# A change to a kernel

A Trainium2 kernel in Tile. Each change is traced through the code before it is run; then its result is given, and at the end why.

## The inputs

From the reference program:

~~~python
D_MODEL = 1024
BATCH = 1
SEQ = 512
DEPTH = 1
ATT_HEADS = 16
ATT_KV_HEADS = 2
ATT_HEAD_DIM = 64
WINDOW = 128
ATT_BLOCK = 128
SSD_EXPAND = 2
SSD_D_INNER = SSD_EXPAND * D_MODEL
SSD_HEAD_DIM = 64
SSD_HEADS = SSD_D_INNER // SSD_HEAD_DIM
SSD_GROUPS = 4
SSD_STATE = 128
SSD_CONV = 4
SSD_CHUNK = 128
FFN_HIDDEN = -(-8 * D_MODEL // (3 * 256)) * 256
LN_EPS = 1e-5
RMS_EPS = 1e-5
DEEPNORM_ALPHA = (2 * DEPTH) ** 0.25
DEEPNORM_BETA = (8 * DEPTH) ** -0.25
Q_DIM = ATT_HEADS * ATT_HEAD_DIM
KV_DIM = ATT_KV_HEADS * ATT_HEAD_DIM
BC_DIM = SSD_GROUPS * SSD_STATE
CONV_DIM = SSD_D_INNER + 2 * BC_DIM
IN_SIZES = (Q_DIM, KV_DIM, KV_DIM, SSD_D_INNER, SSD_D_INNER, BC_DIM, BC_DIM, SSD_HEADS, 2 * D_MODEL)
IN_DIM = sum(IN_SIZES)
kernel_name = 'hybrid_ssd_swa_sink_alibi_deepnorm'
~~~

The reference program's inputs, by name, type and shape:

~~~text
x: float32 [1, 512, 1024]
ln_in_g: float32 [1024]
ln_in_b: float32 [1024]
w_in: float32 [1, 1024, 8480]
conv_w: float32 [1, 4, 3072]
conv_b: float32 [1, 3072]
dt_bias: float32 [1, 32]
a_log: float32 [1, 32]
d_skip: float32 [1, 32]
ssd_norm_w: float32 [1, 2048]
att_sinks: float32 [1, 16]
w_ssd_out: float32 [1, 2048, 1024]
w_att_out: float32 [1, 1024, 1024]
w_mix_out: float32 [1, 1024, 1024]
ln_mix_g: float32 [1, 1024]
ln_mix_b: float32 [1, 1024]
w_ffn_gate: float32 [1, 1024, 2816]
w_ffn_up: float32 [1, 1024, 2816]
w_ffn_down: float32 [1, 2816, 1024]
ln_ffn_g: float32 [1, 1024]
ln_ffn_b: float32 [1, 1024]
~~~

## The kernel

This version passes the check below.

~~~python
from contextlib import ExitStack
from functools import partial
import numpy as np
import concourse.bass as bass
import concourse.tile as tile
from concourse import mybir
from concourse.masks import make_identity
from concourse._compat import with_exitstack
F32 = mybir.dt.float32
F32R = mybir.dt.float32r
I32 = mybir.dt.int32
AF = mybir.ActivationFunctionType
ALU = mybir.AluOpType
AX = mybir.AxisListType
P = 128
S = 512
D = 1024
NT = S // P
KD = D // P
NQ = 8
NG = 4
NH = 32
NF = 22
EPS = 1e-5
ALPHA = 2.0 ** 0.25
BIG = 1e30
LAST = 7
RAW = 4
F_ATT = (2.0, 2.0, 0.5, 5.5, 1.0)
F_SSD = ((6.0, 6.0, 6.0), (6.0, 6.0, 6.0), (6.0, 6.0, 6.0), (5.0, 5.0, 5.0))
F_END = (12.0, 4.0, 8.0)
U_K, U_V, U_Q = 0, 1, 2
U_XBC = 10
U_Z = 34
U_GA = 50
U_GB = 58
U_YB = 66
U_YA = 74
U_MIX = 90
U_FG = 98
U_FU = 120
U_FD = 142
N_UNITS = 164
C_CW = 0
C_CB = 96
C_DS = 120
C_NW = 136
C_DTB = 152
C_LN = 153
N_COLS = 201
@with_exitstack
def kernel_body(
    ctx: ExitStack,
    tc: tile.TileContext,
    x: bass.AP,
    wall: bass.AP,
    wdt: bass.AP,
    pcol: bass.AP,
    a_log: bass.AP,
    sinks: bass.AP,
    ln_in: bass.AP,
    ln_mix: bass.AP,
    ln_ffn: bass.AP,
    out: bass.AP,
):
    nc = tc.nc
    ctx.enter_context(tc.manual_schedule(engines={mybir.EngineType.PE}))
    PSUM = bass.MemoryType.PSUM
    def pool(name, bufs=1, **kw):
        return tc.tile_pool(name=name, bufs=bufs, reuse_waits="tile", **kw)
    def gap(pl, size):
        pl.tile([P, size // 4], F32, name="gap", tag=f"gap{size}")
    const = ctx.enter_context(pool("const"))
    wp = ctx.enter_context(pool("wp"))
    dram = ctx.enter_context(tc.tile_pool(name="dram", bufs=1, space=bass.MemoryType.DRAM))
    ident = const.tile([P, P], F32, name="ident")
    make_identity(nc, ident)
    tri = const.tile([P, P], F32, name="tri")
    nc.gpsimd.memset(tri, 1.0)
    nc.gpsimd.affine_select(
        out=tri, in_=tri, pattern=[[1, P]], compare_op=ALU.is_ge, fill=0.0,
        base=0, channel_multiplier=-1,
    )
    ones = const.tile([P, P], F32, name="ones")
    nc.gpsimd.memset(ones, 1.0)
    ones_r = const.tile([P, P], F32R, name="ones_r")
    nc.scalar.copy(out=ones_r, in_=ones)
    eps_t = const.tile([P, 1], F32, name="eps_t")
    nc.gpsimd.memset(eps_t, EPS)
    pc = const.tile([P, N_COLS], F32, name="pc")
    class Units:
        def __init__(self, order, ahead, slots):
            self.order, self.ahead, self.slots = order, ahead, slots
            self.raws, self.split, self.nload, self.nsplit, self.pos = {}, {}, 0, 0, 0
        def load(self, upto):
            while self.nload < min(upto, len(self.order)):
                w = wp.tile([P, D], F32, name="w_raw", tag="w_raw", bufs=RAW)
                nc.sync.dma_start(out=w, in_=wall[self.order[self.nload]])
                self.raws[self.nload] = w
                self.nload += 1
        def prepare(self, upto, eng=None, copy=None):
            while self.nsplit < min(upto, len(self.order)):
                self.load(self.nsplit + RAW)
                w = self.raws.pop(self.nsplit)
                slot = self.slots(self.nsplit, self.order[self.nsplit])
                if len(slot) == 2:
                    hi, lo = slot
                else:
                    pl, tag, bufs = slot
                    hi = pl.tile([P, D], F32R, name="w_hi", tag=tag + "h", bufs=bufs)
                    lo = pl.tile([P, D], F32R, name="w_lo", tag=tag + "l", bufs=bufs)
                (copy or nc.scalar.copy)(out=hi, in_=w)
                self.last = (eng or nc.vector).tensor_sub(out=lo, in0=w, in1=hi.bitcast(F32))
                self.split[self.nsplit] = (hi, lo)
                self.nsplit += 1
        def next(self, unit, kt=KD, ahead=None):
            assert self.order[self.pos] == unit, (self.pos, self.order[self.pos], unit)
            self.prepare(self.pos + (self.ahead if ahead is None else ahead))
            self.pos += 1
            return tuple(a.rearrange("p (k n) -> p k n", k=kt) for a in self.split.pop(self.pos - 1))
    def mm3(ps, lhs, rhs, start, stop):
        (lh, ll), (rh, rl) = lhs, rhs
        nc.tensor.matmul(ps, lh, rh, start=start, stop=False)
        nc.tensor.matmul(ps, lh, rl, start=False, stop=False)
        nc.tensor.matmul(ps, ll, rh, start=False, stop=stop)
    class Filler:
        def __init__(self):
            self.q, self.done, self.owed = [], set(), 0.0
        def add(self, name, gen):
            self.q.append((name, gen))
        def step(self):
            while self.q:
                name, gen = self.q[0]
                try:
                    next(gen)
                    return True
                except StopIteration:
                    self.q.pop(0)
                    self.done.add(name)
            return False
        def fill(self, us):
            self.owed += us / 0.65
            while self.owed >= 1.0 and self.step():
                self.owed -= 1.0
            self.owed = min(self.owed, 1.0)
        def need(self, name):
            while name not in self.done:
                if not self.step():
                    assert name in self.done, name
                self.owed -= 1.0
    def ln_stats(pl, src, between=None, cuts=(0, 512, 1024)):
        n = len(cuts) - 1
        st = pl.tile([P, 4, 6], F32, name="ln_st", tag="ln_st", bufs=2)[:, 0:n]
        for i in range(n):
            nc.vector.bn_stats(out=st[:, i], in_=src[:, cuts[i]:cuts[i + 1]])
            if i == 0 and between:
                between()
        mv = pl.tile([P, 2], F32, name="ln_mv", tag="ln_mv", bufs=3)
        nc.vector.bn_aggr(out=mv, in_=st)
        rs = pl.tile([P, 1], F32, name="ln_rs", tag="ln_rs", bufs=3)
        nc.scalar.activation(rs, mv[:, 1:2], AF.Sqrt, bias=eps_t, scale=1.0)
        return mv[:, 0:1], rs
    def normalize(src, mean, rs):
        nc.vector.tensor_scalar(
            out=src, in0=src, scalar1=mean, scalar2=rs, op0=ALU.subtract, op1=ALU.mult)
    def affine(src, dst, gb):
        first = nc.gpsimd.tensor_mul(dst, src, gb[:, 0])
        nc.gpsimd.tensor_add(dst, dst, gb[:, 1])
        return first
    def load_gb(gb, ap, eng=nc.sync):
        eng.dma_start(out=gb, in_=ap.unsqueeze(0).broadcast_to([P, 2, D]))
    def transposed_k(pp, f, srcs, k, ln, hi, lo, lo_eng, on_act=False, between=None):
        n = len(srcs) * P
        ps = pp.tile([P, n], F32, name="ps_tr", tag="ax")
        for i, t in enumerate(srcs):
            nc.tensor.transpose(ps[:, i * P:(i + 1) * P], t[:, k * P:(k + 1) * P], ident)
            if between:
                between(i)
        g = pc[:, C_LN + 16 * ln + k:C_LN + 16 * ln + k + 1]
        b = pc[:, C_LN + 16 * ln + 8 + k:C_LN + 16 * ln + 8 + k + 1]
        nc.scalar.activation(hi, ps, AF.Identity, bias=b, scale=g)
        if on_act:
            nc.scalar.activation(f, ps, AF.Identity, bias=b, scale=g)
        else:
            nc.vector.tensor_scalar(out=f, in0=ps, scalar1=g, scalar2=b, op0=ALU.mult, op1=ALU.add)
        return lo_eng.tensor_sub(out=lo, in0=f, in1=hi.bitcast(F32))
    def split_to(hi, lo, src):
        nc.scalar.copy(out=hi, in_=src)
        return nc.vector.tensor_sub(out=lo, in0=src, in1=hi.bitcast(F32))
    h_d = dram.tile([S, D], F32, name="h_d")
    a_d = dram.tile([P, P], F32, name="a_d")
    e_d = dram.tile([P, P], F32, name="e_d")
    def xbc(g):
        return [U_XBC + 16 + g, U_XBC + 20 + g] + [U_XBC + 4 * g + t for t in range(4)]
    x0 = xbc(0)
    order = [U_K, U_V, U_Q, U_Q + 1, U_Q + 2]
    for t in range(3, NQ):
        order += [x0.pop(0), U_Q + t]
    order += x0
    order += [U_GB + f for f in range(KD)]
    order += [U_YB + f for f in range(KD)]
    for g in range(NG):
        if g + 1 < NG:
            order += xbc(g + 1)
        order += [U_Z + 4 * g + t for t in range(4)]
        if g > 0:
            order += [U_YA + 4 * (g - 1) + i for i in range(4)]
    order += [U_GA + f for f in range(KD)] + [U_YA + 12 + i for i in range(4)]
    units = Units(
        order, 3, lambda i, u: (kv_w[:, 2 * i], kv_w[:, 2 * i + 1]) if i < 2 else (wp, "w_", 3))
    p1 = ctx.enter_context(ExitStack())
    ph1 = p1.enter_context(pool("ph1"))
    psA = p1.enter_context(tc.tile_pool(name="psA", bufs=3, space=PSUM, reuse_waits="tile"))
    psX = p1.enter_context(tc.tile_pool(name="psX", bufs=5, space=PSUM, reuse_waits="tile"))
    hT_hi = ph1.tile([P, KD, S], F32R, name="hT_hi")
    hT_lo = ph1.tile([P, KD, S], F32R, name="hT_lo")
    filler = Filler()
    fill, need = filler.fill, filler.need
    def axt(shape, name):
        return psX.tile(shape, F32, name=name, tag="ax")
    def acc_tile(name):
        return psA.tile([P, S], F32, name=name, tag="mm")
    def product(unit, a_hi, a_lo, evac):
        ps = acc_tile("ps_mm")
        hi, lo = units.next(unit)
        for k in range(KD):
            mm3(ps, (hi[:, k], lo[:, k]), (a_hi[:, k], a_lo[:, k]), k == 0, k == KD - 1)
            if k == KD - 1:
                evac(ps)
            yield
    def cols(t):
        return t.rearrange("p (g j c t) -> p g j c t", g=NG, j=2, c=NT)
    dtv = const.tile([P, P], F32, name="dtv")
    dec = const.tile([P, P], F32, name="dec")
    cdec = const.tile([P, P], F32, name="cdec")
    nac = const.tile([P, P], F32, name="nac")
    gap(const, 32)
    def dt_chain(dtr, ps):
        nc.scalar.activation(dtr, ps[0:NH], AF.Identity, bias=pc[0:NH, C_DTB:C_DTB + 1], scale=1.0)
        nc.vector.tensor_add(dtr, dtr, ps[NH:2 * NH])
        yield
        w = ph1.tile([P, 9 * P], F32, name="dt_w", tag="tB")
        xd, ee, ss, s2, pl, dA, acT, eT, ea = (w[:, i * P:(i + 1) * P] for i in range(9))
        ea = ea[:, 0:NH]
        pst = axt([P, NT, NH], "ps_dtT")
        for c in range(NT):
            nc.tensor.transpose(pst[:, c], dtr[:, c * P:(c + 1) * P], ident[0:NH, 0:NH])
        xd5 = cols(xd)
        pst5 = pst.rearrange("p c (g t j) -> p g j c t", g=NG, t=4)
        for g in range(NG):
            nc.vector.tensor_copy(xd5[:, g], pst5[:, g])
        nc.vector.scalar_tensor_tensor(out=ee, in0=xd, scalar=-1.0, in1=xd, op0=ALU.mult, op1=ALU.min)
        first = nc.scalar.activation(ee, ee, AF.Exp)
        nc.vector.tensor_scalar_add(ss, ee, 2.0)
        nc.vector.reciprocal(ss, ss)
        nc.vector.tensor_mul(ss, ss, ee)
        nc.vector.tensor_mul(s2, ss, ss)
        nc.vector.tensor_scalar_mul(pl, s2, 1.0 / 17.0)
        for n in range(7, 0, -1):
            nc.vector.scalar_tensor_tensor(
                out=pl, in0=pl, scalar=1.0 / (2 * n + 1), in1=s2, op0=ALU.add, op1=ALU.mult)
        nc.vector.scalar_tensor_tensor(out=pl, in0=pl, scalar=1.0, in1=ss, op0=ALU.add, op1=ALU.mult)
        nc.vector.tensor_scalar_max(xd, xd, 0.0)
        nc.vector.scalar_tensor_tensor(out=dtv, in0=pl, scalar=2.0, in1=xd, op0=ALU.mult, op1=ALU.add)
        with tc.issue_after(first.ins):
            nc.scalar.activation(ea, al_b, AF.Exp)
        ea5 = ea.rearrange("p (g t j) -> p g j t", g=NG, t=4)
        dA5, dt5 = cols(dA), cols(dtv)
        for g in range(NG):
            for j in range(2):
                nc.vector.scalar_tensor_tensor(
                    out=dA5[:, g, j], in0=dt5[:, g, j], scalar=-1.0,
                    in1=ea5[:, g, j].unsqueeze(1).broadcast_to([P, NT, 4]), op0=ALU.mult, op1=ALU.mult)
        yield
        ps1 = axt([P, P], "ps_ac")
        nc.tensor.matmul(ps1, tri, dA, start=True, stop=True)
        ps2 = axt([P, P], "ps_tot")
        nc.tensor.matmul(ps2, ones, dA, start=True, stop=True)
        ps3 = axt([P, P], "ps_acT")
        nc.tensor.matmul(ps3, dA, tri, start=True, stop=True)
        nc.vector.tensor_scalar_mul(nac, ps1, -1.0)
        nc.scalar.activation(cdec, ps2, AF.Exp)
        nc.vector.tensor_add(dec, ps2, nac)
        nc.scalar.activation(dec, dec, AF.Exp)
        nc.vector.tensor_copy(acT, ps3)
        nc.scalar.activation(eT, ps3, AF.Exp)
        nc.gpsimd.dma_start(out=a_d, in_=acT)
        nc.gpsimd.dma_start(out=e_d, in_=eT)
        yield
    xbc_t = {}
    def g_xbc(g, i):
        if i < 2:
            unit_i = 16 + 4 * i + g
            dst = ph1.tile([P, S], F32, name="bc_f", tag="bc", bufs=4)
        else:
            unit_i = 4 * g + i - 2
            dst = ph1.tile([P, S], F32, name="xs_f", tag="xs", bufs=8)
        xbc_t[g, i] = dst
        def evac(ps):
            acc = ph1.tile([P, S], F32, name="cacc", tag="cacc", bufs=2) if g > 0 else dst
            cw = C_CW + 4 * unit_i
            nc.scalar.activation(
                acc, ps, AF.Identity, bias=pc[:, C_CB + unit_i:C_CB + unit_i + 1], scale=pc[:, cw + 3:cw + 4])
            for d in range(1, 4):
                nc.vector.scalar_tensor_tensor(
                    out=acc[:, d:], in0=ps[:, :S - d], scalar=pc[:, cw + 3 - d:cw + 4 - d],
                    in1=acc[:, d:], op0=ALU.mult, op1=ALU.add)
            if g > 0:
                nc.scalar.activation(dst, acc, AF.Silu)
        yield from product(U_XBC + unit_i, hT_hi, hT_lo, evac)
    at_stack = ExitStack()
    at = at_stack.enter_context(pool("att", side="right"))
    x_sb = at.tile([P, NT, D], F32, name="x_sb", tag="attT_lo")
    kv_w = at.tile([P, 4, D], F32R, name="kv_w", tag="attT_hi")
    wdt_sb = at.tile([P, KD, NH], F32, name="wdt_sb")
    wdt_r = at.tile([P, KD, P], F32R, name="wdt_r")
    wdt_hi, wdt_lo = wdt_r[:, :, 0:NH], wdt_r[:, :, NH:2 * NH]
    nc.gpsimd.memset(wdt_r[:, :, 2 * NH:].bitcast(F32), 0.0)
    kd = [at.tile([P, 2, S], F32R, name=f"kd{i}") for i in range(2)]
    v_sb = at.tile([P, NT, P], F32, name="v_sb")
    q_t = {}
    def evac_q(t, ps):
        q_t[t] = at.tile([P, 2, S], F32R, name="q_f", tag="q_f", bufs=2)
        for j in range(2):
            own, other = (slice(64 * h, 64 * h + 64) for h in (j, 1 - j))
            nc.scalar.mul(out=q_t[t][own, j], in_=ps[own], mul=0.125)
            nc.vector.scalar_tensor_tensor(
                out=q_t[t][other, j], in0=ps[own], scalar=0.125, in1=q_t[t][own, j].bitcast(F32),
                op0=ALU.mult, op1=ALU.subtract)
    def g_q(t):
        yield from product(U_Q + t, hT_hi, hT_lo, lambda ps: evac_q(t, ps))
    def g_gb(f):
        yield from product(
            U_GB + f, hT_hi, hT_lo, lambda ps: nc.scalar.copy(out=tB[:, f], in_=ps))
    def g_yb(f):
        yield from product(
            U_YB + f, attT_hi, attT_lo,
            lambda ps: nc.vector.tensor_tensor(out=tB[:, f], in0=tB[:, f], in1=ps, op=ALU.mult))
    def scores(t):
        kv, q = t // 4, q_t[t]
        bp = at.tile([P, 2, 2, P], F32, name="bp", tag="bp", bufs=2)
        with tc.issue_after(dve_ins.ins):
            for j in range(2):
                nc.vector.tensor_scalar_mul(bp[:, j], relm, -(2.0 ** (-0.5 * (2 * t + j + 1))))
        sc = at.tile([P, 2, NT, P], F32, name="sc", tag="sc", bufs=2)
        for j in range(2):
            for half in range(2):
                ps = axt([P, 2, 2, P], "ps_sc")
                for i in range(2):
                    n = 2 * half + i
                    ks = slice(max(n - 1, 0) * P, (n + 1) * P)
                    def keys(a):
                        return a.unsqueeze(1).broadcast_to([a.shape[0], 2, P]) if n == 0 else a
                    nc.tensor.matmul(
                        ps[:, i], q[:, j, n * P:(n + 1) * P], keys(kd[kv][:, 0, ks]), start=True, stop=False)
                    nc.tensor.matmul(
                        ps[:, i], q[:, j, n * P:(n + 1) * P], keys(kd[kv][:, 1, ks]), start=False, stop=True)
                nb = slice(1 - half, 2)
                nc.vector.copy_predicated(
                    out=ps[:, nb, 1], mask=beyond.unsqueeze(1).broadcast_to([P, 1 + half, P]), data=ps[:, nb, 0])
                nc.vector.tensor_tensor(
                    out=sc[:, j, 2 * half:2 * half + 2], in0=ps[:, :, 1],
                    in1=bp[:, j, 1].unsqueeze(1).broadcast_to([P, 2, P]) if half else bp[:, j], op=ALU.add)
            if j == 0:
                yield
        nm = at.tile([P, 2, NT], F32, name="nm", tag="nm", bufs=2)
        nc.vector.tensor_reduce(out=nm, in_=sc, op=ALU.max, axis=AX.X, negate=True)
        sk = slice(2 * t, 2 * t + 2)
        nc.vector.tensor_tensor(
            out=nm, in0=nm, in1=nsnk[:, sk].unsqueeze(2).broadcast_to([P, 2, NT]), op=ALU.min)
        es = at.tile([P, 2, NT], F32, name="es", tag="es", bufs=2)
        nc.vector.tensor_tensor(
            out=es, in0=nm, in1=snk[:, sk].unsqueeze(2).broadcast_to([P, 2, NT]), op=ALU.add)
        nc.scalar.activation(es, es, AF.Exp)
        sm = at.tile([P, 2, NT], F32, name="sm", tag="sm", bufs=2)
        for j in range(2):
            for n in range(NT):
                a = sc[:, j, n]
                last_exp[0] = nc.scalar.activation(
                    a, a, AF.Exp, bias=nm[:, j, n:n + 1], scale=1.0, accum_out=sm[:, j, n:n + 1])
        nc.vector.tensor_add(sm, sm, es)
        nc.vector.reciprocal(sm, sm)
        for j in range(2):
            nc.gpsimd.tensor_tensor(
                out=sc[:, j], in0=sc[:, j], in1=sm[:, j].unsqueeze(2).broadcast_to([P, NT, P]), op=ALU.mult)
        att_p[t] = sc
        yield
    att_p, last_exp = {}, [None]
    def weighted_values(t):
        kv, sc = t // 4, att_p.pop(t)
        pT = at.tile([P, 2, 7, P], F32, name="pT", tag="pT", bufs=1)
        for j in range(2):
            ps = axt([P, NT, P], "ps_pt")
            for n in range(NT):
                nc.tensor.transpose(ps[:, n], sc[:, j, n], ident)
            nc.scalar.copy(out=pT[:, j, 1::2], in_=ps[:, 1:])
            nc.gpsimd.affine_select(
                out=pT[:, j, 1::2], in_=pT[:, j, 1::2], pattern=[[0, NT - 1], [-1, P]], compare_op=ALU.is_ge,
                fill=0.0, base=-1, channel_multiplier=1)
            nc.vector.tensor_tensor(
                out=pT[:, j, 0::2], in0=ps, in1=tri.unsqueeze(1).broadcast_to([P, NT, P]), op=ALU.mult)
            yield
        ps = axt([P, S], "ps_o")
        for n in (0, 2, 1, 3):
            w = min(2, NT - n)
            for j in range(2):
                nc.tensor.matmul(
                    ps[64 * j:64 * j + 64, n * P:(n + w) * P], v_sb[:, n, kv * 64:kv * 64 + 64],
                    pT[:, j, 2 * n:2 * n + w].rearrange("p b k -> p (b k)"),
                    start=(n == 0), stop=(n == NT - 1))
        split_to(attT_hi[:, t], attT_lo[:, t], ps)
        yield
    x0 = [(0, i) for i in range(6)]
    filler.add("q1", g_q(1))
    filler.add("q2", g_q(2))
    for t in range(3, NQ):
        filler.add(("x",) + x0[0], g_xbc(*x0.pop(0)))
        filler.add(f"q{t}", g_q(t))
    filler.add("x0", g_xbc(*x0.pop(0)))
    for f in range(KD):
        filler.add("gb", g_gb(f))
    rel_i = at.tile([P, 2, P], I32, name="rel_i")
    relm = at.tile([P, 2, P], F32, name="relm")
    beyond = at.tile([P, P], I32, name="beyond")
    def keep(a, past, fill):
        sign = 1 if past else -1
        nc.gpsimd.affine_select(
            out=a, in_=a, pattern=[[sign, P]], compare_op=ALU.is_ge, fill=fill, base=-int(past),
            channel_multiplier=-sign)
    nc.gpsimd.iota(rel_i, pattern=[[P, 2], [-1, P]], base=0, channel_multiplier=1)
    nc.gpsimd.tensor_copy(relm, rel_i)
    keep(relm[:, 0], False, 0.0)
    keep(relm[:, 1], True, 0.0)
    nc.gpsimd.tensor_add(relm[:, 1], relm[:, 1], relm[:, 0])
    keep(relm[:, 0], False, BIG)
    nc.gpsimd.memset(beyond.bitcast(F32), 1.0)
    keep(beyond.bitcast(F32), True, 0.0)
    for ti in range(NT):
        for o in range(2 if ti == 0 else 1):
            os = slice(o * 512, (o + 1) * 512) if ti == 0 else slice(0, D)
            nc.sync.dma_start(out=x_sb[:, ti, os], in_=x[ti * P:(ti + 1) * P, os])
    nc.sync.dma_start(out=wdt_sb, in_=wdt)
    nc.sync.dma_start(out=pc, in_=pcol)
    units.load(3)
    w = []
    ps_warm = acc_tile("ps_warm")[:, 0:P]
    ps = [axt([P, S], "ps_dt"), axt([P, S], "ps_k"), acc_tile("ps_v"), acc_tile("ps_q")]
    f_t = at.tile([P, 3, S], F32, name="f_t", tag="pT")
    x_t = [x_sb[:, ti] for ti in range(NT)]
    def warm_up(n):
        for _ in range(n):
            nc.tensor.transpose(ps_warm, ident, ident)
    def hT_tile(k, **kw):
        return transposed_k(psX, f_t[:, k % 3], x_t, k, 0, hT_hi[:, k], hT_lo[:, k], nc.vector, **kw)
    with tc.manual_schedule(engines={mybir.EngineType.DVE, mybir.EngineType.Activation}):
        nc.scalar.activation(at.tile([P, 1], F32, name="root"), eps_t, AF.Sqrt)
        warm_up(40)
        nmr = at.tile([P, NT + 1], F32, name="nmr")
        def row_scale(ti, mean, rs):
            nc.vector.reciprocal(rs, rs)
            nc.vector.scalar_tensor_tensor(
                out=nmr[:, ti:ti + 1], in0=mean, scalar=-1.0, in1=rs, op0=ALU.mult, op1=ALU.mult)
            nc.scalar.activation(x_t[ti], x_t[ti], AF.Identity, bias=nmr[:, ti:ti + 1], scale=rs)
        def act_stats(src):
            junk = f_t.rearrange("p a b -> p (a b)")[:, 0:D]
            mv = at.tile([P, 2], F32, name="ln_mv", tag="ln_mv", bufs=3)
            nc.scalar.activation(junk, src, AF.Identity, scale=1.0 / D, accum_out=mv[:, 0:1])
            nm = nmr[:, NT:NT + 1]
            nc.scalar.mul(out=nm, in_=mv[:, 0:1], mul=-1.0)
            nc.scalar.activation(junk, src, AF.Square, bias=nm, accum_out=mv[:, 1:2])
            rs = at.tile([P, 1], F32, name="ln_rs", tag="ln_rs", bufs=3)
            nc.scalar.activation(rs, mv[:, 1:2], AF.Sqrt, bias=eps_t, scale=1.0 / D)
            return mv[:, 0:1], rs
        row_scale(0, *ln_stats(at, x_t[0]))
        st1 = act_stats(x_t[1])
        st2 = ln_stats(at, x_t[2])
        st3 = ln_stats(at, x_t[3], partial(row_scale, 1, *st1))
        nc.vector.reciprocal(st2[1], st2[1])
        normalize(x_t[2], *st2)
        nc.vector.reciprocal(st3[1], st3[1])
        for a in (slice(0, 256), slice(256, D)):
            normalize(x_t[3][:, a], *st3)
        units.prepare(1)
        hT_tile(0, between=lambda i: warm_up(8 * (i < 3)))
        nc.scalar.copy(out=wdt_hi, in_=wdt_sb)
        nc.vector.tensor_sub(out=wdt_lo, in0=wdt_sb, in1=wdt_hi.bitcast(F32))
        units.prepare(2)
        hT_tile(1)
        units.prepare(3)
        w += [units.next(u, ahead=0) for u in (U_K, U_V, U_Q)]
        def part(k, o, a, b):
            nc.tensor.matmul(ps[o], w[o - 1][a][:, k], (hT_hi, hT_lo)[b][:, k],
                             start=k + a + b == 0, stop=k == KD - 1 and b == 1)
        def part_dt(k, b):
            nc.tensor.matmul(ps[0], wdt_r[:, k], (hT_hi, hT_lo)[b][:, k],
                             start=k + b == 0, stop=k == KD - 1 and b == 1)
        for o, a, b in ((1, 0, 0), (1, 1, 0), (2, 0, 0), (1, 0, 1), (2, 0, 1)):
            part(0, o, a, b)
        part_dt(0, 0)
        part_dt(0, 1)
        part(0, 2, 1, 0)
        for k in range(KD):
            if k > 0:
                for o in (1, 2):
                    for a in range(2):
                        part(k, o, a, 0)
                part_dt(k, 0)
                if k == 1:
                    part(0, 3, 0, 0)
                    part(0, 3, 0, 1)
                part(k, 3, 0, 0)
                part_dt(k, 1)
                for o in (1, 2):
                    part(k, o, 0, 1)
                if k == 1:
                    part(0, 3, 1, 0)
                part(k, 3, 1, 0)
                part(k, 3, 0, 1)
            if k + 2 < KD:
                dve_ins = hT_tile(k + 2)
            if k in (3, 5):
                units.prepare(4 + k // 5)
    for ti in range(NT):
        nc.gpsimd.dma_start(out=h_d[ti * P:(ti + 1) * P], in_=x_sb[:, ti])
    al_b = at.tile([P, NH], F32, name="al_b")
    snk = at.tile([P, 16], F32, name="snk")
    nsnk = at.tile([P, 16], F32, name="nsnk")
    gap(at, 320)
    nc.sync.dma_start(out=al_b, in_=a_log.unsqueeze(0).broadcast_to([P, NH]))
    nc.sync.dma_start(out=snk, in_=sinks.unsqueeze(0).broadcast_to([P, 16]))
    with tc.issue_after(dve_ins.ins):
        nc.vector.tensor_scalar_mul(nsnk, snk, -1.0)
    dtc = dt_chain(at.tile([NH, S], F32, name="dtr"), ps[0])
    next(dtc)
    def evac_k(kv):
        own = slice(64 * kv, 64 * kv + 64)
        for half in (own, slice(64 - 64 * kv, 128 - 64 * kv)):
            nc.scalar.copy(out=kd[kv][half, 0], in_=ps[1][own])
            nc.vector.tensor_sub(out=kd[kv][half, 1], in0=ps[1][own], in1=kd[kv][own, 0].bitcast(F32))
    evac_k(0)
    evac_q(0, ps[3])
    vT = at.tile([P, S], F32, name="vT", tag="pT")
    nc.scalar.copy(out=vT, in_=ps[2])
    evac_k(1)
    fill(2.6)
    psv = axt([P, NT, P], "ps_vt")
    for c in range(NT):
        nc.tensor.transpose(psv[:, c], vT[:, c * P:(c + 1) * P], ident)
    nc.vector.tensor_copy(v_sb, psv)
    fill(4.5)
    s0 = scores(0)
    next(s0)
    fill(2.5)
    next(s0)
    fill(6.0)
    tB = ph1.tile([P, KD, S], F32, name="tB", tag="tB")
    attT_hi = at.tile([P, NQ, S], F32R, name="attT_hi", tag="attT_hi")
    attT_lo = at.tile([P, NQ, S], F32R, name="attT_lo", tag="attT_lo")
    gap(at, 288)
    for t in range(NQ):
        if t + 1 < NQ:
            need(f"q{t + 1}")
            s1 = scores(t + 1)
            next(s1)
            fill(F_ATT[0])
            next(s1)
        else:
            s1 = None
            fill(F_ATT[0])
        fill(F_ATT[1])
        if t in (1, 3):
            next(dtc)
        wv = weighted_values(t)
        next(wv)
        fill(F_ATT[2])
        next(wv)
        fill(F_ATT[3])
        next(wv)
        fill(F_ATT[4])
    need("gb")
    while any(n == "gb" for n, _ in filler.q):
        filler.step()
    with tc.issue_after(last_exp[0].ins):
        for f in range(KD):
            nc.scalar.activation(tB[:, f], tB[:, f], AF.Sigmoid)
        for i in range(6):
            nc.scalar.activation(xbc_t[0, i], xbc_t[0, i], AF.Silu)
    for f in range(KD):
        filler.add("yb", g_yb(f))
    need("gb")
    while "yb" not in filler.done or any(n == "yb" for n, _ in filler.q):
        filler.step()
    at_stack.close()
    ya_stack = p1.enter_context(ExitStack())
    l2 = ya_stack.enter_context(pool("l2"))
    yacc = l2.tile([P, KD, S], F32, name="yacc")
    ssd_stack = ExitStack()
    sd = ssd_stack.enter_context(pool("ssd", side="right"))
    ar = a_d.rearrange("(g j c t) l -> g c j (t l)", g=NG, j=2, c=NT)
    er = e_d.rearrange("(g j c t) l -> g c j (t l)", g=NG, j=2, c=NT)
    dt5, dec5, cd5, nac5 = cols(dtv), cols(dec), cols(cdec), cols(nac)
    z_t, y_t, yn_t, L_t, E_t, a_t, h_t = {}, {}, {}, {}, {}, {}, {}
    def ssd_pre(i):
        g, c = divmod(i, NT)
        L = sd.tile([P, 2, 4, P], F32, name="L", tag="L", bufs=3)
        L_t[i] = L
        nc.sync.dma_start(
            out=L.rearrange("p j t l -> p j (t l)"),
            in_=ar[g, c].unsqueeze(0).broadcast_to([P, 2, 4 * P]))
        if c > 0:
            E = sd.tile([P, 4, P], F32, name="E", tag="E", bufs=2)
            E_t[i] = E
            for j in range(2):
                nc.sync.dma_start(
                    out=E[64 * j:64 * j + 64].rearrange("p t l -> p (t l)"),
                    in_=er[g, c, j].unsqueeze(0).broadcast_to([64, 4 * P]))
        for j in range(2):
            nc.gpsimd.tensor_tensor(
                out=L[:, j], in0=L[:, j], in1=nac5[:, g, j, c].unsqueeze(2).broadcast_to([P, 4, P]), op=ALU.add)
        Lf = L.rearrange("p j t l -> p (j t) l")
        nc.gpsimd.affine_select(
            out=Lf, in_=Lf, pattern=[[0, 8], [1, P]], compare_op=ALU.is_ge, fill=-BIG,
            base=0, channel_multiplier=-1)
        nc.scalar.activation(L, L, AF.Exp)
    def ssd_a(i):
        g, c = divmod(i, NT)
        cs = slice(c * P, (c + 1) * P)
        b_f, c_f = xbc_t[g, 0], xbc_t[g, 1]
        xs = [xbc_t[g, 2 + t] for t in range(4)]
        if c == 0:
            y = sd.tile([P, 4, S], F32, name="y_g", tag="y_g", bufs=1)
            y_t[g] = y
            for t in range(4):
                nc.scalar.mul(out=y[:, t], in_=xs[t], mul=pc[:, C_DS + 4 * g + t:C_DS + 4 * g + t + 1])
        L = L_t[i]
        ps = axt([P, P], "ps_cb")
        nc.tensor.matmul(ps, b_f[:, cs], c_f[:, cs], start=True, stop=True)
        cb = sd.tile([P, P], F32, name="cb", tag="cb", bufs=2)
        nc.scalar.copy(out=cb, in_=ps)
        Lf = L.rearrange("p j t l -> p (j t) l")
        nc.vector.tensor_tensor(out=Lf, in0=Lf, in1=cb.unsqueeze(1).broadcast_to([P, 8, P]), op=ALU.mult)
        ps = axt([P, 4, 2, 64], "ps_x")
        for t in range(4):
            nc.tensor.transpose(ps[:, t].rearrange("p j d -> p (j d)"), xs[t][:, cs], ident)
        X = sd.tile([P, 4, 2, 64], F32, name="X", tag="X", bufs=2)
        for j in range(2):
            nc.vector.tensor_tensor(
                out=X[:, :, j], in0=ps[:, :, j],
                in1=dt5[:, g, j, c].unsqueeze(2).broadcast_to([P, 4, 64]), op=ALU.mult)
        bt = Xd = None
        if c < NT - 1:
            ps = axt([P, P], "ps_bt")
            nc.tensor.transpose(ps, b_f[:, cs], ident)
            bt = sd.tile([P, P], F32, name="bt", tag="bt", bufs=2)
            nc.scalar.copy(out=bt, in_=ps)
            Xd = sd.tile([P, 4, 2, 64], F32, name="Xd", tag="Xd", bufs=2)
            for j in range(2):
                nc.gpsimd.tensor_tensor(
                    out=Xd[:, :, j], in0=X[:, :, j],
                    in1=dec5[:, g, j, c].unsqueeze(2).broadcast_to([P, 4, 64]), op=ALU.mult)
        a_t[i] = (X, bt, Xd)
    def ssd_b(i):
        g, c = divmod(i, NT)
        cs = slice(c * P, (c + 1) * P)
        y, c_f, L = y_t[g], xbc_t[g, 1], L_t.pop(i)
        X, bt, Xd = a_t.pop(i)
        h_prev = h_t.pop(g, None)
        if c < NT - 1:
            pss = axt([P, 4, 2, 64], "ps_st")
            nc.tensor.matmul(
                pss.rearrange("p t j d -> p (t j d)"), bt, Xd.rearrange("p t j d -> p (t j d)"),
                start=True, stop=True)
            h = sd.tile([P, 4, 2, 64], F32, name="h_st", tag="h_st", bufs=2)
            h_t[g] = h
            if c == 0:
                nc.scalar.copy(out=h, in_=pss)
            else:
                for j in range(2):
                    nc.gpsimd.tensor_tensor(
                        out=h[:, :, j], in0=h_prev[:, :, j],
                        in1=cd5[:, g, j, c].unsqueeze(2).broadcast_to([P, 4, 64]), op=ALU.mult)
                nc.vector.tensor_add(h, h, pss)
        if c > 0:
            pso = axt([P, 4, P], "ps_yo")
            for t in range(4):
                nc.tensor.matmul(
                    pso[:, t], h_prev[:, t].rearrange("p j d -> p (j d)"), c_f[:, cs], start=True, stop=True)
            yo = sd.tile([P, 4, P], F32, name="yo", tag="tmp", bufs=3)
            nc.vector.tensor_mul(yo, pso, E_t.pop(i))
            nc.gpsimd.tensor_add(y[:, :, cs], y[:, :, cs], yo)
        yield
        psd = axt([P, 4, P], "ps_yd")
        for t in range(4):
            for j in range(2):
                nc.tensor.matmul(
                    psd[64 * j:64 * j + 64, t], X[:, t, j], L[:, j, t], start=True, stop=True)
        nc.vector.tensor_add(y[:, :, cs], y[:, :, cs], psd)
        yield
    def g_z(g, t):
        def evac(ps):
            z = sd.tile([P, S], F32, name="z", tag="z", bufs=4)
            nc.scalar.activation(z, ps, AF.Silu)
            z_t[g, t] = z
        yield from product(U_Z + 4 * g + t, hT_hi, hT_lo, evac)
    def gate_norm(g):
        y = y_t[g]
        sq = sd.tile([P, S], F32, name="sq", tag="sq")
        for t in range(4):
            nc.vector.tensor_mul(y[:, t], y[:, t], z_t.pop((g, t)))
            if t == 0:
                nc.scalar.square(out=sq, in_=y[:, t])
            else:
                s1 = sd.tile([P, S], F32, name="s1", tag="tmp", bufs=3)
                nc.scalar.square(out=s1, in_=y[:, t])
                nc.gpsimd.tensor_add(sq, sq, s1)
        sqr = [sd.tile([P, S], F32R, name="sqr", tag="tmp", bufs=3) for _ in range(2)]
        split_to(*sqr, sq)
        yield
        ps = axt([P, S], "ps_ms")
        for i in range(2):
            nc.tensor.matmul(ps, ones_r, sqr[i], start=i == 0, stop=i == 1)
        nc.scalar.activation(sq, ps, AF.Sqrt, bias=eps_t, scale=1.0 / 512.0)
        nc.vector.reciprocal(sq, sq)
        yield
        yh = l2.tile([P, 4, S], F32R, name="yh", tag="yh", bufs=1)
        yl = l2.tile([P, 4, S], F32R, name="yl", tag="yl", bufs=1)
        for t in range(4):
            i = 4 * g + t
            nc.vector.scalar_tensor_tensor(
                out=y[:, t], in0=y[:, t], scalar=pc[:, C_NW + i:C_NW + i + 1], in1=sq,
                op0=ALU.mult, op1=ALU.mult)
            split_to(yh[:, t], yl[:, t], y[:, t])
        yn_t[g] = (yh, yl)
        yield
    def g_ya(g, i, evac):
        ps = [acc_tile("ps_mm"), acc_tile("ps_mm")]
        hi, lo = units.next(U_YA + 4 * g + i, 4)
        yh, yl = yn_t[g]
        for u in range(2):
            us = slice(u * P, (u + 1) * P)
            for k in range(4):
                mm3(ps[u], (hi[:, k, us], lo[:, k, us]), (yh[:, k], yl[:, k]), k == 0, k == 3)
                if k == 3:
                    evac(2 * i + u, ps[u])
                yield
    def evac_ya(g):
        def evac(f, ps):
            if g == 0:
                nc.scalar.copy(out=yacc[:, f], in_=ps)
            else:
                nc.vector.tensor_add(yacc[:, f], yacc[:, f], ps)
        return evac
    sga = {}
    def g_ga(f):
        def evac(ps):
            sga[f] = ph1.tile([P, S], F32, name="sga", tag="xs", bufs=8)
            nc.scalar.activation(sga[f], ps, AF.Sigmoid)
            nc.gpsimd.tensor_mul(yacc[:, f], yacc[:, f], sga[f])
            nc.gpsimd.tensor_add(yacc[:, f], yacc[:, f], tB[:, f])
        yield from product(U_GA + f, hT_hi, hT_lo, evac)
    def add_stage(g):
        if g + 1 < NG:
            for i in range(6):
                filler.add(f"x{g + 1}", g_xbc(g + 1, i))
        for t in range(4):
            filler.add(f"z{g}{t}", g_z(g, t))
        if g > 0:
            for i in range(4):
                filler.add(f"ya{g - 1}{i}", g_ya(g - 1, i, evac_ya(g - 1)))
        if g == NG - 1:
            for f in range(KD):
                filler.add(f"ga{f}", g_ga(f))
    def all_done(prefix):
        while any(str(n).startswith(prefix) for n, _ in filler.q):
            filler.step()
    ssd_pre(0)
    ssd_pre(1)
    ssd_a(0)
    fill(4.0)
    norm = iter(())
    for i in range(NG * NT):
        g, c = divmod(i, NT)
        if c == 0 and g > 0:
            norm = gate_norm(g - 1)
            next(norm)
        if c == 0:
            add_stage(g)
        f0, f1, f2 = F_SSD[g]
        if i + 2 < NG * NT:
            ssd_pre(i + 2)
        if i + 1 < NG * NT:
            if c == NT - 1:
                all_done(f"x{g + 1}")
            ssd_a(i + 1)
        fill(f0)
        b = ssd_b(i)
        next(b)
        go = c > 0 or g == NG - 1
        fill(f1)
        if go:
            next(norm, None)
        next(b)
        fill(f2)
        if go:
            next(norm, None)
        if c == NT - 1:
            all_done(f"z{g}")
            if g > 0:
                all_done(f"ya{g - 1}")
    norm = gate_norm(NG - 1)
    next(norm)
    fill(F_END[0])
    next(norm)
    fill(F_END[1])
    next(norm)
    fill(F_END[2])
    gap(sd, 480)
    ssd_stack.close()
    r3s = ExitStack()
    r3 = r3s.enter_context(pool("r3", side="right"))
    mT_hi = r3.tile([P, KD, S], F32R, name="mT_hi")
    mT_lo = r3.tile([P, KD, S], F32R, name="mT_lo")
    def evac_mix(f, ps):
        s = sga.pop(f)
        nc.vector.tensor_mul(s, s, ps)
        nc.vector.tensor_add(s, s, yacc[:, f])
        last_lo[0] = split_to(mT_hi[:, f], mT_lo[:, f], s)
    last_lo = [None]
    all_done("ga")
    for i in range(4):
        filler.add("e", g_ya(3, i, evac_mix))
    all_done("e")
    p1.close()
    order = [U_MIX + k for k in range(KD)] + [U_MIX, U_FG, U_FU, U_FG + 1, U_FU + 1]
    for f in range(2, NF):
        order += [U_FG + f, U_FU + f, U_FD + f - 2]
    order += [U_FD + NF - 2, U_FD, U_FD + NF - 1] + [U_FD + f for f in range(1, NF)]
    ph2 = ctx.enter_context(pool("ph2"))
    units = Units(
        order, 3,
        lambda i, u: (ph2, "wf_", 4) if 4 <= i < 8 or U_FG <= u < U_FD or 0 < len(order) - i - 3 <= 4
        else (wp, "w_", 3))
    h2 = ph2.tile([P, NT, D], F32, name="h2")
    h2T_hi = ph2.tile([P, KD, S], F32R, name="h2T_hi")
    h2T_lo = ph2.tile([P, KD, S], F32R, name="h2T_lo")
    psn = ctx.enter_context(ExitStack())
    psX = psn.enter_context(tc.tile_pool(name="psN", bufs=2, space=PSUM, side="right"))
    psm = ctx.enter_context(ExitStack())
    ps0 = psm.enter_context(tc.tile_pool(name="psM0", bufs=3, space=PSUM, reuse_waits="tile"))
    ps1 = psm.enter_context(tc.tile_pool(name="psM1", bufs=3, space=PSUM, reuse_waits="tile"))
    gb1 = ph2.tile([P, 2, D], F32, name="gb1", tag="ln_gb")
    load_gb(gb1, ln_in, nc.scalar)
    res = []
    for ti in range(NT):
        hr = r3.tile([P, D], F32, name="h_r", tag="h_r", bufs=4)
        nc.scalar.dma_start(out=hr, in_=h_d[ti * P:(ti + 1) * P])
        first = affine(hr, hr, gb1)
        if ti == 0:
            tc.add_manual_dep(
                first.ins, last_lo[0].ins.name,
                mybir.DependencyInfo(mybir.DependencyClass.Sync, mybir.DependencyReason.DATA), reason="ports")
        res.append(hr)
    def h2T_tile(half, k, **kw):
        cs = slice(256 * half, 256 * half + 256)
        return transposed_k(
            psX, r3.tile([P, 256], F32, name="ln_f", tag="ln_f", bufs=3), [res[2 * half], res[2 * half + 1]], k, 1,
            h2T_hi[:, k, cs], h2T_lo[:, k, cs], nc.gpsimd, **kw)
    mix_w = []
    for half in range(2):
        toks = (2 * half, 2 * half + 1)
        acc = {}
        for ti in toks:
            acc[ti] = [pp.tile([P, S], F32, name="ps_mix", tag="mm")
                       for pp in ((ps1, ps1), (ps0, ps0), (ps1, ps0), (ps1, ps1))[ti]]
        for step in range(KD):
            if half == 0:
                mix_w.append(units.next(U_MIX + step, 2, ahead=min(3, KD - step)))
            elif step == KD - 1:
                mix_w[0] = units.next(U_MIX, 2, ahead=0)
            k = (4, 5, 6, 7, 1, 2, 3, 0)[step] if half else step
            hi, lo = mix_w[k]
            for ti in toks:
                ts = slice(ti * P, (ti + 1) * P)
                for o in range(2):
                    mm3(acc[ti][o], (mT_hi[:, k, ts], mT_lo[:, k, ts]), (hi[:, o], lo[:, o]),
                        step == 0, step == KD - 1)
            if half == 1:
                if step >= 4:
                    units.prepare(KD + 2 * step - 6)
                if 3 <= step < 7:
                    h2T_tile(0, 2 * (step - 3))
                    h2T_tile(0, 2 * (step - 3) + 1)
        for ti in toks:
            hr = res[ti]
            for o in range(2):
                os = slice(o * 512, (o + 1) * 512)
                nc.vector.scalar_tensor_tensor(
                    out=hr[:, os], in0=hr[:, os], scalar=ALPHA, in1=acc[ti][o], op0=ALU.mult, op1=ALU.add)
            mean, rs = ln_stats(r3, hr)
            nc.vector.reciprocal(rs, rs)
            normalize(hr, mean, rs)
    psm.close()
    psF = ctx.enter_context(tc.tile_pool(name="psF", bufs=4, space=PSUM, reuse_waits="tile"))
    def ff_product(ps, w, cs, between=None):
        hi, lo = w
        for k in range(KD):
            mm3(ps[:, cs], (hi[:, k], lo[:, k]), (h2T_hi[:, k, cs], h2T_lo[:, k, cs]), k == 0, k == KD - 1)
            if between:
                between(k)
    h2T_next = iter(range(KD))
    def second_half(k):
        nonlocal h2T_last
        if k % 2:
            h2T_last = h2T_tile(1, next(h2T_next))
    h2T_last = None
    gb2 = ph2.tile([P, 2, D], F32, name="gb2", tag="ln_gb")
    load_gb(gb2, ln_mix)
    first = []
    for i, u in enumerate((U_FG, U_FU, U_FG + 1, U_FU + 1)):
        first.append((psF.tile([P, S], F32, name="ps_ff", tag="mm"), units.next(u, ahead=4 - i)))
    for i, (ps, w) in enumerate(first):
        ff_product(ps, w, slice(0, 256), second_half if i > 1 else None)
    for ps, w in first:
        ff_product(ps, w, slice(256, 512))
    with tc.issue_after(h2T_last.ins):
        for ti in range(NT):
            affine(res[ti], h2[:, ti], gb2)
    psn.close()
    gap(r3, 96)
    r3s.close()
    psD = ctx.enter_context(tc.tile_pool(name="psD", bufs=4, space=PSUM, reuse_waits="tile"))
    r4 = ctx.enter_context(pool("r4", side="right"))
    hB_hi = r4.tile([P, NF, S // 2], F32R, name="hB_hi")
    hB_lo = r4.tile([P, NF, S // 2], F32R, name="hB_lo")
    gb3 = ph2.tile([P, 2, D], F32, name="gb3", tag="ln_gb")
    load_gb(gb3, ln_ffn)
    hA = {}
    def hidden(f, pg, pu):
        sg = r4.tile([P, S], F32, name="sgf", tag="sgf", bufs=2)
        nc.scalar.activation(sg, pg, AF.Silu)
        nc.vector.tensor_mul(sg, sg, pu)
        hA_hi = r4.tile([P, S // 2], F32R, name="hA_hi", tag="hA_hi", bufs=3)
        hA_lo = r4.tile([P, S // 2], F32R, name="hA_lo", tag="hA_lo", bufs=3)
        split_to(hA_hi, hA_lo, sg[:, 0:256])
        split_to(hB_hi[:, f], hB_lo[:, f], sg[:, 256:512])
        hA[f] = (hA_hi, hA_lo)
    def down(ps, hl, f, o, wd, end=NF):
        hi, lo = wd
        mm3(ps, hl, (hi[:, o], lo[:, o]), f == 0, f == end - 1)
    def cut(hl, i):
        return tuple(a[:, i * P:(i + 1) * P] for a in hl)
    def residual(ti, y, os, acc):
        nc.vector.scalar_tensor_tensor(
            out=y[:, os], in0=h2[:, ti, os], scalar=ALPHA, in1=acc, op0=ALU.mult, op1=ALU.add)
    def final(ti, acc=None, y=None, cuts=(0, 512, 1024)):
        if acc:
            y = r4.tile([P, D], F32, name="y_o", tag="y_o", bufs=2)
            for o in range(2):
                residual(ti, y, slice(o * 512, (o + 1) * 512), acc[o])
        mean, rs = ln_stats(r4, y, cuts=cuts)
        nc.vector.reciprocal(rs, rs)
        for c0, c1 in zip(cuts, cuts[1:]):
            os = slice(c0, c1)
            nc.vector.scalar_tensor_tensor(
                out=y[:, os], in0=y[:, os], scalar=mean, in1=gb3[:, 0, os], op0=ALU.subtract, op1=ALU.mult)
            nc.vector.scalar_tensor_tensor(
                out=y[:, os], in0=y[:, os], scalar=rs, in1=gb3[:, 1, os], op0=ALU.mult, op1=ALU.add)
            nc.sync.dma_start(out=out[ti * P:(ti + 1) * P, os], in_=y[:, os])
    accA = [[psD.tile([P, S], F32, name="ps_da", tag="dn") for _ in range(2)] for _ in range(2)]
    def down_a(f):
        wd = units.next(U_FD + f, 2)
        hl = hA.pop(f)
        for i in range(2):
            for o in range(2):
                down(accA[i][o], cut(hl, i), f, o, wd)
    def down_b(f):
        wd = units.next(U_FD + f, 2)
        for i in range(2):
            for o in range(2):
                down(accB[i][o], cut((hB_hi[:, f], hB_lo[:, f]), i), f, o, wd, NF - LAST if i + o == 2 else NF)
    hidden(0, first[0][0], first[1][0])
    hidden(1, first[2][0], first[3][0])
    for f in range(2, NF):
        pss = []
        for u in (U_FG, U_FU):
            ps = psF.tile([P, S], F32, name="ps_ff", tag="mm")
            ff_product(ps, units.next(u + f), slice(0, S))
            pss.append(ps)
        hidden(f, *pss)
        down_a(f - 2)
    down_a(NF - 2)
    accB = [[psF.tile([P, S], F32, name="ps_db", tag="mm") for _ in range(2)] for _ in range(2)]
    down_b(0)
    down_a(NF - 1)
    for f in range(1, NF - LAST):
        down_b(f)
        if f in (4, 9):
            final(f // 5, accA[f // 5])
    last = [(f, units.next(U_FD + f, 2, ahead=LAST - f + NF - LAST)) for f in range(NF - LAST, NF)]
    y3 = r4.tile([P, D], F32, name="y_o", tag="y_o", bufs=2)
    residual(3, y3, slice(512, 1024), accB[1][1])
    for i, o in ((0, 0), (0, 1), (1, 0)):
        for f, wd in last:
            down(accB[i][o], cut((hB_hi[:, f], hB_lo[:, f]), i), f, o, wd)
        if o == 1:
            final(2, accB[0])
    residual(3, y3, slice(0, 512), accB[1][0])
    for cs in (slice(0, 256), slice(256, 512)):
        ps = psD.tile([P, 256], F32, name="ps_end", tag="dn")
        for f, wd in last:
            mm3(ps, cut((hB_hi[:, f], hB_lo[:, f]), 1), [a[:, 1, cs] for a in wd], f == NF - LAST, f == NF - 1)
        ys = y3[:, 512 + cs.start:512 + cs.stop]
        nc.vector.tensor_add(ys, ys, ps)
    final(3, y=y3, cuts=(0, 512, 768, 1024))
    gap(r4, 96)
_INS = ['x', 'wall', 'wdt', 'pcol', 'a_log', 'sinks', 'ln_in', 'ln_mix', 'ln_ffn']
_OUTS = [((512, 1024), 'float32')]
def _layout(inp):
    a = {k: np.asarray(v) for k, v in inp.items()}
    w_in = a['w_in'][0]
    def tiles(w, k):
        n = 1024 // k
        kk = w.shape[0] // P
        return w.reshape(kk // k, k, P, w.shape[1] // n, n).transpose(0, 3, 2, 1, 4).reshape(-1, P, 1024)
    o = 0
    part = {}
    for name, size in (('q', 1024), ('k', 128), ('v', 128), ('z', 2048), ('xs', 2048), ('b', 512),
                       ('c', 512), ('dt', 32), ('ga', 1024), ('gb', 1024)):
        part[name] = w_in[:, o:o + size]
        o += size
    wall = np.concatenate(
        [tiles(part[n], 8) for n in ('k', 'v', 'q', 'xs', 'b', 'c', 'z', 'ga', 'gb')]
        + [tiles(a['w_att_out'][0], 8), tiles(a['w_ssd_out'][0], 4), a['w_mix_out'][0].reshape(8, P, 1024),
           tiles(a['w_ffn_gate'][0], 8), tiles(a['w_ffn_up'][0], 8), a['w_ffn_down'][0].reshape(22, P, 1024)])
    wdt = part['dt'].reshape(8, P, 32).transpose(1, 0, 2)
    cw = a['conv_w'][0].reshape(4, 24, P).transpose(2, 1, 0).reshape(P, 96)
    cb = a['conv_b'][0].reshape(24, P).T
    ds = np.repeat(a['d_skip'][0].reshape(16, 2), 64, axis=1).T
    nw = a['ssd_norm_w'][0].reshape(16, P).T
    dtb = np.tile(a['dt_bias'][0], 4).reshape(P, 1)
    lns = [a['ln_in_g'], a['ln_in_b'], a['ln_mix_g'][0], a['ln_mix_b'][0], a['ln_ffn_g'][0], a['ln_ffn_b'][0]]
    pcol = np.concatenate([cw, cb, ds, nw, dtb] + [v.reshape(8, P).T for v in lns], axis=1)
    return {
        'x': a['x'][0], 'wall': wall, 'wdt': wdt, 'pcol': pcol, 'a_log': a['a_log'][0],
        'sinks': a['att_sinks'][0],
        'ln_in': np.stack([a['ln_in_g'], a['ln_in_b']]),
        'ln_mix': np.stack([a['ln_mix_g'][0], a['ln_mix_b'][0]]),
        'ln_ffn': np.stack([a['ln_ffn_g'][0], a['ln_ffn_b'][0]]),
    }
def kernel(**inputs):
    import numpy as _np
    import concourse.bacc as _bacc
    import concourse.tile as _tile
    from concourse import mybir as _mybir
    from concourse.bass_utils import run_bass_kernel_spmd as _run
    laid = _layout(inputs)
    nc = _bacc.Bacc("TRN2", target_bir_lowering=False, num_devices=1)
    arrays, args = {}, []
    for name in _INS:
        a = _np.ascontiguousarray(laid[name])
        arrays[f"in_{name}_dram"] = a
        args.append(nc.dram_tensor(f"in_{name}_dram", a.shape, _mybir.dt.from_np(a.dtype), kind="ExternalInput").ap())
    for i, (shape, dtype) in enumerate(_OUTS):
        dt = _mybir.dt.from_np(_np.dtype(dtype))
        args.append(nc.dram_tensor(f"out_{i}_dram", shape, dt, kind="ExternalOutput").ap())
    with _tile.TileContext(nc) as tc:
        kernel_body(tc, *args)
    r = _run(nc, [arrays], core_ids=[0])
    got = tuple(r.results[0][f"out_{i}_dram"] for i in range(len(_OUTS)))
    return got[0].reshape(1, 512, 1024)
~~~

## The check

Each version is built for the chip and then run in the instruction-level simulator with its race detector on. The run must end, and the outputs must be finite and agree with the reference within bounds. A version can fail by a data race, a semaphore race, a deadlock, NaN or inf, wrong values, a read of memory that it has not written, or a refusal by the build. The simulator fills memory that was never written with NaN and refuses most reads of bytes that still belong to an earlier tile. Tile gives a tile its slot at its first write; tiles of one tag take their slots in the order in which the code first writes them, while other ready work may be reordered; a deadlock over slots is found when the kernel is built.

## Change 1, to the kernel above

~~~diff
--- before.py
+++ after.py
@@ -481,7 +481,7 @@
         for a in (slice(0, 256), slice(256, D)):
             normalize(x_t[3][:, a], *st3)
         units.prepare(1)
-        hT_tile(0, between=lambda i: warm_up(8 * (i < 3)))
+        hT_tile(0, between=lambda i: warm_up(36 * (i == 0)))
         nc.scalar.copy(out=wdt_hi, in_=wdt_sb)
         nc.vector.tensor_sub(out=wdt_lo, in0=wdt_sb, in1=wdt_hi.bitcast(F32))
         units.prepare(2)
@@ -614,14 +614,13 @@
                 nc.sync.dma_start(
                     out=E[64 * j:64 * j + 64].rearrange("p t l -> p (t l)"),
                     in_=er[g, c, j].unsqueeze(0).broadcast_to([64, 4 * P]))
-        for j in range(2):
-            nc.gpsimd.tensor_tensor(
-                out=L[:, j], in0=L[:, j], in1=nac5[:, g, j, c].unsqueeze(2).broadcast_to([P, 4, P]), op=ALU.add)
         Lf = L.rearrange("p j t l -> p (j t) l")
         nc.gpsimd.affine_select(
             out=Lf, in_=Lf, pattern=[[0, 8], [1, P]], compare_op=ALU.is_ge, fill=-BIG,
             base=0, channel_multiplier=-1)
-        nc.scalar.activation(L, L, AF.Exp)
+        for j in range(2):
+            for t in range(4):
+                nc.scalar.activation(L[:, j, t], L[:, j, t], AF.Exp, bias=nac5[:, g, j, c, t:t + 1], scale=1.0)
     def ssd_a(i):
         g, c = divmod(i, NT)
         cs = slice(c * P, (c + 1) * P)
@@ -738,6 +737,14 @@
         yh, yl = yn_t[g]
         for u in range(2):
             us = slice(u * P, (u + 1) * P)
+            if g == NG - 1 and i == u == 0:
+                for a, b in ((hi, yh), (lo, yh), (hi, yl)):
+                    for k in range(4):
+                        nc.tensor.matmul(ps[u], a[:, k, us], b[:, k], start=a is hi and b is yh and k == 0,
+                                         stop=b is yl and k == 3)
+                evac(2 * i + u, ps[u])
+                yield
+                continue
             for k in range(4):
                 mm3(ps[u], (hi[:, k, us], lo[:, k, us]), (yh[:, k], yl[:, k]), k == 0, k == 3)
                 if k == 3:
@@ -860,6 +867,8 @@
                 first.ins, last_lo[0].ins.name,
                 mybir.DependencyInfo(mybir.DependencyClass.Sync, mybir.DependencyReason.DATA), reason="ports")
         res.append(hr)
+    gb2 = ph2.tile([P, 2, D], F32, name="gb2", tag="ln_gb")
+    load_gb(gb2, ln_mix, nc.gpsimd)
     def h2T_tile(half, k, **kw):
         cs = slice(256 * half, 256 * half + 256)
         return transposed_k(
@@ -913,8 +922,6 @@
         if k % 2:
             h2T_last = h2T_tile(1, next(h2T_next))
     h2T_last = None
-    gb2 = ph2.tile([P, 2, D], F32, name="gb2", tag="ln_gb")
-    load_gb(gb2, ln_mix)
     first = []
     for i, u in enumerate((U_FG, U_FU, U_FG + 1, U_FU + 1)):
         first.append((psF.tile([P, S], F32, name="ps_ff", tag="mm"), units.next(u, ahead=4 - i)))
~~~

### Trace

1. The hunks, in order.
 - Hunk 1: the `between` callback of `hT_tile(0, ...)`. It adds PE transposes into `ps_warm` (psA, tag "mm") between the transposes into `ps_tr`.
 - Hunk 2: `ssd_pre`. Two gpsimd adds of `nac5` into `L` go; one Exp over `L` becomes eight with a bias column. It touches `L` (ssd, tag "L", bufs=3) and `nac`.
 - Hunk 3: `g_ya`, only for g = 3, i = 0, u = 0. It reorders 12 matmuls into `ps[0]` and leaves one yield in place of four.
 - Hunks 4 and 5: `gb2` (ph2, tag "ln_gb", one slot) is made and loaded earlier, from the gpsimd queue instead of sync.

2. Hunk 1, counts. Four sources give i = 0..3. Before, `8 * (i < 3)` gave 8, 8, 8, 0 = 24; now `36 * (i == 0)` gives 36, 0, 0, 0. `range(0)` emits nothing, so the callback remains legal for i = 1..3. `ps_warm` is the first 128 columns of one bank; `ps_v` and `ps_q` take the other two psA slots, and `ps_tr` is in psX. Does any warm transpose clear bits that an open group needs? The `ps_warm` bank holds no accumulation, and the groups in `ps[0..3]` start after `hT_tile(1)` in the PE program order. `ident` was written before the earlier `warm_up(40)`. The next "mm" tile needs the `ps_warm` slot only after these transposes, which precede it in the fixed PE order. Nothing is left open here.

3. Hunk 2, the algebra. Before: L[s,j,t,l] = a_l + nac_s, then the mask, then Exp. Now the mask is applied to a_l, then Exp(1.0 * L + bias). For kept places (l >= s, from `pattern=[[0, 8], [1, P]]`, `channel_multiplier=-1`) the argument is a_l - a_s, the same sum. For masked places it is -1e30 + nac_s, still about -1e30 in fp32, and Exp gives 0. The Trainium skill's page on ScalarE activation LUTs states that ACTIVATE computes func(scale * in + bias) in fp32, so the order of the add and the scale is right. Could the unmasked half overflow? It is overwritten with -BIG before any Exp runs, so no inf appears on the way.

4. Hunk 2, indices. `nac5 = cols(nac)` has axes p, g, j, c, t of 128, 4, 2, 4, 4. `nac5[:, g, j, c, t:t + 1]` is [128, 1]; at i = 0 the columns run through j*16 + t, at i = 6 (g = 1, c = 2) through 32 + 16j + 8 + t, at i = 15 through 96 + 16j + 12 + t, with a maximum of 96 + 16 + 12 + 3 = 127. The removed form used `nac5[:, g, j, c]` with t broadcast along l, so column t pairs with `L[:, j, t]` in both. `L[:, j, t]` is [128, 128], in SBUF, fp32, legal for ScalarE in place.

5. Hunk 2, who writes and who waits. `nac` is written by `nc.vector.tensor_scalar_mul(nac, ps1, -1.0)` in the third part of `dtc`. The `next(dtc)` calls are: one before the loop, then t = 1 and t = 3, so all three parts are traced before `ssd_pre(0)`. The reader moves from gpsimd to ScalarE; Tile draws the edge from the tile access itself. The DMA into `L` is followed by the `affine_select`, which now is the first reader and writer; the eight Exps read what it wrote, and the `tensor_tensor` in `ssd_a` covers all of `Lf`, so it depends on all eight, which together cover j = 0..1 and t = 0..3.
 The removed gpsimd adds were also the only Pool producers before the `affine_select`; is a wait lost with them? The select depends on the DMA itself, so the edge moves onto it. With bufs=3, `ssd_pre(i + 2)` uses the slot of `L` i - 1, whose last reader is the `psd` matmul of `ssd_b(i - 1)`, earlier in PE order. No cycle.

6. Hunk 3, the flags. `hi` and `lo` come from `units.next`, and `yh, yl = yn_t[g]`; the loop's tuple holds these same objects, so `a is hi` and `b is yh` are true identity tests. Trips: (hi,yh) k = 0 has start=True, and k = 1..3 have False; (lo,yh) k = 0..3 has start False because `a is hi` fails, stop False; (hi,yl) k = 0..3 has start False because `b is yh` fails, and k = 3 has stop=True. That is 12 matmuls with one start, the first, and one stop, the last. Across all k, the set is hi·yh + lo·yh + hi·yl, which is exactly what `mm3` sums. Only the fp32 addition order differs.

7. Hunk 3, the bank and the generator. `ps[0]` is a whole [128, 512] bank, and `ps[1]` is another slot, so no second start lands in this bank while the group is open. The Trainium skill's PSUM page says that the first matmul of a group clears the bits and the others add where bits are set; all 12 outputs cover the same 512 columns. `evac(0, ps[0])` runs after the stop. `continue` then goes to u = 1, which runs the old path with `evac(1, ps[1])`. Does the missing yield upset a count? g = 3 is added only as "e" and consumed by `all_done("e")`, which steps until the queue has none; no `fill` follows. `yn_t[3]` is set by the last `next(norm)` before `ssd_stack.close()`, and `sga[0]` by `all_done("ga")`. `mm3` reads of `yl` now come after eight matmuls on `yh`; both are still produced by ACT and DVE without needing these matmuls. Closed.

8. Hunks 4 and 5, the slot. Order of first writes under "ln_gb": `gb1` (scalar DMA), `gb2`, `gb3`. This order is unchanged. `gb2` must wait for the readers of `gb1`: the four `affine(hr, hr, gb1)` calls, eight gpsimd instructions, all written above the new line. Could the Pool queue block on itself? The new DMA waits on Pool instructions written before it; those need `h_d` loads on the scalar queue and `last_lo[0]`, whose writers run in the mix evacuation, before `p1.close()`. The "h_r" tag has bufs=4 for four tiles. None of these needs anything queued after the DMA on Pool, such as the `lo_eng` subtractions of `h2T_tile`. No cycle.

9. Hunks 4 and 5, ordering on one engine. The DMA now follows on the very queue that reads `gb1`. The Trainium skill's GPSIMD page warns that consecutive Pool instructions are no barrier between the Q7 cores, so queue order alone would leave a write over `gb1` unordered with the `tensor_add` reading it. What closes it is the tile release: `gb2` is a new tile of the tag, and its slot is handed over only on a release that depends on all accessors of `gb1`, so a semaphore wait is drawn.
 The operand: a plain fp32 to fp32 broadcast source, legal from gpsimd, 128 partitions of at most two 4 KiB runs. Readers: `affine(res[ti], h2[:, ti], gb2)` still comes later and under the same name; `gb3` waits for those readers as before. No code between the old and new places uses another `gb2`, and the tag's size and slot count do not grow.

10. Weighing. Steps 2 to 8 each end on a code line that closes the question, and the arithmetic is unchanged save rounding order. The riskiest new access is the gpsimd DMA into the slot of `gb1` behind gpsimd readers, closed by the tag reuse at `gb2 = ph2.tile([P, 2, D], F32, name="gb2", tag="ln_gb")`, whose release covers all eight readers. The forecast is that the version builds, runs to the end and agrees with the reference.

Verdict before the run: it passes the check (chance of passing: 91 in 100).

### Result

The version passed the check. It also gave the right result on a Trainium2 chip.

## Why change 1 passed

A near version produced NaN or inf:

~~~text
NonfiniteError: dt.float32@L_2165_set:[[1024, 128], [1, 128]]_acted has 8 nonfinite elements, 0.048828125%
~~~

From that version to this one:

~~~diff
--- before.py
+++ after.py
@@ -615,11 +615,11 @@
                     out=E[64 * j:64 * j + 64].rearrange("p t l -> p (t l)"),
                     in_=er[g, c, j].unsqueeze(0).broadcast_to([64, 4 * P]))
+        Lf = L.rearrange("p j t l -> p (j t) l")
+        nc.gpsimd.affine_select(
+            out=Lf, in_=Lf, pattern=[[0, 8], [1, P]], compare_op=ALU.is_ge, fill=-BIG,
+            base=0, channel_multiplier=-1)
         for j in range(2):
             for t in range(4):
                 nc.scalar.activation(L[:, j, t], L[:, j, t], AF.Exp, bias=nac5[:, g, j, c, t:t + 1], scale=1.0)
-        Lf = L.rearrange("p j t l -> p (j t) l")
-        nc.gpsimd.affine_select(
-            out=Lf, in_=Lf, pattern=[[0, 8], [1, P]], compare_op=ALU.is_ge, fill=0.0,
-            base=0, channel_multiplier=-1)
     def ssd_a(i):
         g, c = divmod(i, NT)
@@ -738,4 +738,12 @@
         for u in range(2):
             us = slice(u * P, (u + 1) * P)
+            if g == NG - 1 and i == u == 0:
+                for a, b in ((hi, yh), (lo, yh), (hi, yl)):
+                    for k in range(4):
+                        nc.tensor.matmul(ps[u], a[:, k, us], b[:, k], start=a is hi and b is yh and k == 0,
+                                         stop=b is yl and k == 3)
+                evac(2 * i + u, ps[u])
+                yield
+                continue
             for k in range(4):
                 mm3(ps[u], (hi[:, k, us], lo[:, k, us]), (yh[:, k], yl[:, k]), k == 0, k == 3)
~~~

The easiest place to break was the exponent in `ssd_pre`. `dA` is negative, because it is -1.0 times `dtv`, a softplus and so positive, times `ea`, which is an Exp, and `acT` is its running sum. For kept places (l >= s), a_l plus `nac` is zero or below, so Exp stays at most about 1. For l < s the same sum is positive and can pass the fp32 range of Exp.

The `affine_select` with `fill=-BIG`, placed before the eight `nc.scalar.activation(L[:, j, t], ..., bias=nac5[...])`, keeps this right: the masked places (l < s) become -1e30 plus a bias, and Exp gives 0.

The near version runs those Exps first and selects afterwards with `fill=0.0`. It also lacks the new branch of `g_ya`, which does not touch `L`. Its message names `L` and `_acted` over a 128 by 128 pattern, one `L[:, j, t]` block. Its 8 elements are 8/16384 = 0.048828125%. The places are not printed, but they must have l < s: the kept places have the same Exp argument in both versions, and the version that passed has them finite.

The later select would have put 0.0 there. The check stops at the activation's output, so the deciding rule, nonfinite on the way, comes from the check and the message. Whether the near version gives the right result on a chip is not run.

In the kernel before the change, the mask also stood before `nc.scalar.activation(L, L, AF.Exp)`.

The trace in hindsight. The forecast was right. Step 3 decided it: "It is overwritten with -BIG before any Exp runs", which is exactly the order the near version lacks. Step 3 did not work out the sign of the sum for l < s. The recounts hold: 24 and 36 warm transposes, maximum column 127, 12 matmuls, eight readers of `gb1`. Step 10 ranked the `gb2` DMA riskiest, while the fault shown next door was in the mask order. Step 9's wait on the release rests on the builder's described behaviour, and the pass shows no race in the simulator there; the chip run gave the right result.

To carry over. When a bias is folded into an Exp beside a causal mask, check that the mask's large negative fill is applied before the Exp, and work out the sign of the exponent in the masked half.
